# A change to a kernel

A Trainium2 kernel in raw Bass. Each change is traced through the code before it is run; then its result is given, and at the end why.

## The inputs

From the reference program:

~~~python
D_MODEL = 1024
BATCH = 1
SEQ = 512
DEPTH = 2
HEAD_DIM = 64
MEM_LEN = 256
NORM_EPS = 1e-6
Q_BLOCK = 128
NEG_INF = -1e30
FORCE_SCORE = 1e9
NSA_HEADS = 8
NSA_KV_HEADS = 2
NSA_GROUP = NSA_HEADS // NSA_KV_HEADS
NSA_CMP_LEN = 32
NSA_CMP_STRIDE = 16
NSA_SEL_LEN = 64
NSA_TOP_N = 8
NSA_WINDOW = 512
NSA_Q_BLOCK = 64
SWA_HEADS = 8
SWA_KV_HEADS = 2
SWA_GROUP = SWA_HEADS // SWA_KV_HEADS
SWA_WINDOW = 128
MLA_HEADS = 8
MLA_Q_RANK = 256
MLA_KV_RANK = 128
MLA_NOPE_DIM = 64
MLA_ROPE_DIM = 32
MLA_V_DIM = 64
ROPE_THETA = 10000.0
FOX_HEADS = 8
XA_HEADS = 4
N_BRANCH = 4
BRANCH_WIDTH = 512
D_FF = ((8 * D_MODEL + 3 * 256 - 1) // (3 * 256)) * 256
NSA_Q_COLS = NSA_HEADS * HEAD_DIM
NSA_KV_COLS = NSA_KV_HEADS * HEAD_DIM
SWA_Q_COLS = SWA_HEADS * HEAD_DIM
SWA_KV_COLS = SWA_KV_HEADS * HEAD_DIM
FOX_COLS = FOX_HEADS * HEAD_DIM
IN_COLS = sum(IN_SPLITS)
kernel_name = "hybrid_nsa_swa_mla_fox_gated_trunk"
~~~

The reference program's inputs, by name, type and shape:

~~~text
x: float32 [1, 512, 1024]
mem: float32 [1, 256, 1024]
positions: int32 [1, 512]
mix_norm_pre: float32 [2, 1024]
w_in: float32 [2, 1024, 4032]
nsa_cmp_w: float32 [2, 2, 32, 64, 64]
nsa_cmp_pe: float32 [2, 2, 32, 64]
swa_sinks: float32 [2, 8]
mla_q_norm: float32 [2, 256]
mla_w_q_up: float32 [2, 256, 768]
mla_kv_norm: float32 [2, 128]
mla_w_kv_up: float32 [2, 128, 1024]
fox_f_bias: float32 [2, 8]
w_branch: float32 [2, 4, 512, 1024]
w_gate: float32 [2, 4, 1024, 1024]
w_out: float32 [2, 1024, 1024]
mix_norm_post: float32 [2, 1024]
xa_norm_pre: float32 [2, 1024]
xa_mem_norm: float32 [2, 1024]
xa_w_q: float32 [2, 1024, 256]
xa_w_kv: float32 [2, 1024, 512]
xa_w_o: float32 [2, 256, 1024]
xa_norm_post: float32 [2, 1024]
ffn_norm_pre: float32 [2, 1024]
ffn_w_in: float32 [2, 1024, 5632]
ffn_w_out: float32 [2, 2816, 1024]
ffn_norm_post: float32 [2, 1024]
~~~

## The kernel

This version passes the check below. Parts that the changes do not touch are left out, as marked.

~~~python
import math
from contextlib import ExitStack
import concourse.bass as bass
import numpy as np
from concourse import mybir
from concourse.alu_op_type import AluOpType as ALU
F32 = mybir.dt.float32
F32R = mybir.dt.float32r
I32 = mybir.dt.int32
ACT = mybir.ActivationFunctionType
P = 128
S = 512
NT = S // P
# ... lines 14 to 19 left out
HD = 64
H = 8
KVH = 2
GROUP = H // KVH
# ... lines 24 to 26 left out
NC = (S - CMP_LEN) // CMP_STRIDE + 1
NCP = NC + 1
WINDOW = 128
ROT = 32
QR, KVR = 256, 128
# ... lines 32 to 37 left out
CREDIT = 2
RING = 4
# ... lines 40 to 44 left out
TURNED = slice(R_R, P)
def offsets(parts):
    at, out = 0, {}
# ... lines 48 to 54 left out
UB, NU = offsets(UNITS)
CHUNKS = [("misc", 1), ("nsa", 10), ("gate0", 8), ("swa", 6), ("br0", 8), ("gate1", 8), ("mla", 3),
          ("br1", 8), ("qup", 8), ("kvup", 8), ("gate2", 8), ("br2", 8), ("fox", 12), ("gate3", 8), ("br3", 8),
          ("wout", 8), ("xkv", 4), ("xq", 2), ("xo", 8), ("ffin", 2 * FK), ("ffout", KT)]
# ... lines 59 to 65 stand in the diff
IB, NIT = offsets(ITEMS)
OUTS = [("nsa", 4), ("swa", 8), ("mla", 8), ("fox", 8), ("xa", XH)]
OB, NOUT = offsets(OUTS)
GROUPED = [("cmp", 1), ("sel", 1), ("win", 1), ("swa", 1)]
KGB, NKG = offsets(GROUPED)
NORMS = [("mix_pre", KT), ("latent", 3), ("mix_post", KT), ("xa_pre", KT), ("xa_post", KT),
         ("ffn_pre", KT), ("ffn_post", KT)]
SQB, NSQ = offsets(NORMS)
NB_OF = {name: i for i, (name, _) in enumerate(NORMS)}
NNORM = len(NORMS)
ADDED = ("mix_post", "xa_post", "ffn_post")
# ... lines 77 to 83 left out
assert NU % 2 == 0 and NCH % 2 == 0 and NTN % 2 == 0 and NHD % 2 == 0, (NU, NCH, NTN, NHD)
# ... lines 85 to 95 left out
PJ_K = {"cmp": 4, "sel": 6, "win": 8, "swa": SWA_AT[4], "fox": 4, "xa": 2}
# ... lines 97 to 108 left out
class Pass:
    def __init__(self, name, grouped=False, slopes=False, sink=False, gate=None, filler=(), heads=H):
        self.name, self.grouped, self.slopes, self.sink = name, grouped, slopes, sink
        self.gate, self.filler, self.heads = gate, filler, heads
        self.steps = NT * heads
# ... lines 114 to 117 left out
    def split_at(self, n):
        done = self.done_at(n - 1)
        return -1 if n == 0 else done + 1 + (2 - done) % 4 * (self.rate <= 6)
    def copied_at(self, n):
        done = self.done_at(n)
        return done + 1 + (3 - done) % 4 * (self.rate <= 6)
# ... lines 124 to 136 left out
        return h // 2 if self.grouped else h
    def half(self, h):
        return slice(h % 2 * HD, (h % 2 + 1) * HD)
    def key_slot(self, h):
# ... lines 141 to 146 stand in the diff
def whole(name):
    return [(name, k) for k in range(dict(UNITS)[name])]
GATES_AHEAD = 5
SEL = Pass("sel", grouped=True, slopes=True, gate=1, filler=whole("gate0")[GATES_AHEAD:] + whole("swa")[:2])
WIN = Pass("win", grouped=True, slopes=True, gate=2, filler=whole("swa")[2:])
# ... lines 152 to 154 left out
XA = Pass("xa", heads=XH)
def build(nc, x, mem, positions, mix_norm_pre, w_in, nsa_cmp_w, nsa_cmp_pe, swa_sinks, mla_q_norm, mla_w_q_up,
# ... lines 157 to 159 left out
    with ctx:
        def sb(name, shape, dt=F32, stack=ctx):
            return stack.enter_context(nc.sbuf_tensor(name, shape, dt))
        def sem(name):
            return ctx.enter_context(nc.semaphore(name))
# ... lines 165 to 174 left out
        ident_r = sb("ident_r", [P, P], F32R)
# ... lines 176 to 184 left out
        f_bias = sb("f_bias", [H, L])
        head_sink = sb("head_sink", [P, L * H, 2])
        head_now = sb("head_now", [P, H, 2])
        evac_scale = sb("evac_scale", [P, 2, 12])
        pick = sb("pick", [P, H], F32R)
        with ExitStack() as norms:
            square_sum = sb("square_sum", [P, S], F32, norms)
        cum_rows = sb("cum_rows", [P, S], F32R)
        pair_next = sb("pair_next", [P, S])
        row_sees = sb("row_sees", [P, NT])
        gate_tanh = sb("gate_tanh", [P, NT, 3 * H])
        coef = sb("coef", [P, 3, NT, H])
        mean_sq = sb("mean_sq", [P, 2 * NT])
        mean_part = sb("mean_part", [P, NT])
        rstd = sb("rstd", [P, 2 * NT])
        rstd_hi = sb("rstd_hi", [P, 2 * NT], F32R)
        rstd_lo = sb("rstd_lo", [P, 2 * NT], F32R)
# ... lines 202 to 208 stand in the diff
        cmp_least = sb("cmp_least", [P, KVH, NT * GROUP])
        cmp_total = sb("cmp_total", [P, KVH, NT * GROUP])
        cmp_over = sb("cmp_over", [P, KVH, NT * GROUP])
        kg32 = sb("kg32", [HD, KVH * NCP + 8])[:, 0:KVH * NCP].rearrange("p (h c) -> p h c", h=KVH)
        x_spill = nc.dram_tensor("x_spill", (P, KT, S), F32, kind="Internal").ap()
        mem_hat = nc.dram_tensor("mem_hat", (P, KT, M), F32, kind="Internal").ap()
        acc = [ctx.enter_context(nc.psum_tensor(f"acc{k}", [P, S], F32)) for k in range(2)]
        scores = [ctx.enter_context(nc.psum_tensor(f"scores{k}", [P, S], F32)) for k in range(2)]
        turn = [ctx.enter_context(nc.psum_tensor(f"turn{k}", [P, S], F32)) for k in range(2)]
        o_acc = [ctx.enter_context(nc.psum_tensor(f"o_acc{k}", [P, S], F32)) for k in range(2)]
# ... lines 219 to 222 left out
        with ExitStack() as st:
            p_hi = sb("p_hi", [P, 2, S], F32R, st)
            p_lo = sb("p_lo", [P, 2, S], F32R, st)
            v_hi = sb("v_hi", [P, NT, BW], F32R, st)
            v_lo = sb("v_lo", [P, NT, BW], F32R, st)
            q_tile = sb("q_tile", [P, 4, S], F32R, st)
# ... lines 229 to 269 left out
        SUMS, RBC = scores[0], scores[1]
# ... lines 271 to 285 left out
        exped = sem("exped")
        turned = sem("turned")
        turn_high = sem("turn_high")
        turn_ready = sem("turn_ready")
        applied = sem("applied")
# ... lines 291 to 296 stand in the diff
        squared = sem("squared")
        summed = sem("summed")
        paired = sem("paired")
        pair_used = sem("pair_used")
# ... lines 301 to 411 left out
        def wait_apart(eng, signal, value):
            eng.wait_ge(signal, value)
# ... lines 414 to 443 left out
        def _(sp):
# ... lines 445 to 456 left out
            def slot(u, kts, cols):
                return w_f32[:, u % 2, 0:kts * cols].rearrange("p (k n) -> p k n", k=kts)
# ... lines 459 to 463 left out
            for l in range(L):
# ... lines 465 to 479 left out
                def gate(b):
# ... lines 481 to 493 left out
                for k in range(2):
                    u = UB["qup"] + k
                    sp.wait_ge(w_ready, unit_at(l, u, 0) + 1)
                    heads = slot(u, QR // P, 4 * P).rearrange("p k (h c) -> p k h c", h=4)
# ... lines 498 to 530 left out
        def _(pool):
# ... lines 532 to 584 left out
            def power(l, name):
                many = dict(NORMS)[name]
# ... lines 587 to 606 left out
            for l in range(L):
# ... lines 608 to 615 left out
                for cv in range(2):
                    pool.dma_start(pair_w[cv], nsa_cmp_w[l, cv].rearrange("(m p) d e -> (p d) m e", p=2)).then_inc(
                        pairs_raw, 16)
                    for half in range(2):
                        rows = slice(half * HD, (half + 1) * HD)
# ... lines 621 to 644 left out
        def _(act):
# ... lines 646 to 651 left out
            def evac(l, name, k, j, n, out_ap, in_ap=None, func=ACT.Copy, scale=1.0):
# ... lines 653 to 655 left out
                src = acc[c % 2][0:out_ap.shape[0], 0:out_ap.shape[-1]]
# ... lines 657 to 665 left out
            def square_chunk(l, name, c, src, scale=1.0):
# ... lines 667 to 673 left out
                nc.scalar.activation(squares[:, c % 2, :], src, ACT.Square, scale=scale).then_inc(squared, 1)
            def split_chunk(l, name, c, dst, src):
                act.wait_ge(split_in, l * NSI + (SIB[name] + c + 1))
                nc.scalar.activation(dst, src, ACT.Copy).then_inc(split_high, 1)
            def gained_chunk(l, name, c):
                dst = gained_hi[c] if name == "mix_pre" else h_hi[:, c, :]
# ... lines 680 to 685 left out
            def turn_high_part(l, name, n, k, dst, src):
                t = l * NTN + n + (TB[name] + k)
                act.wait_ge(turned, t + 3)
                nc.scalar.activation(dst, src, ACT.Copy).then_inc(turn_high, 1)
            def value_turns(l, name, count, rows, tiles):
                for n in range(count):
                    bank = turn[(TB[name] + n) % 2]
                    turn_high_part(l, name, 0, n, v_hi[0:rows, 0:tiles, n * P:(n + 1) * P],
                                   bank[0:rows, 0:tiles * P].rearrange("p (t f) -> p t f", t=tiles))
            def group_keys(l, ps, key_chunk=None):
                keys = S if ps else NCP
                act.wait_ge(scored, l * (4 * NHD) + (4 * HB[ps.name] if ps else 0) + 4 * NT)
                if ps is SEL:
                    act.wait_ge(cmp_scored, KVH * (l + 1))
                for kv in range(KVH):
                    for half in range(2):
                        src = proj[kv * HD:(kv + 1) * HD, key_chunk, :] if ps else kg32[:, kv, :]
                        ins = nc.scalar.activation(k_hi[half * HD:(half + 1) * HD, kv, 0:keys], src, ACT.Copy)
                ins.then_inc(kg_high, 1)
            def stage_nsa(l, n):
                wait_chunk_read(act, l, "nsa", 2 + n)
                for h in (2 * n, 2 * n + 1):
                    own = SEL.half(h)
# ... lines 709 to 711 left out
            def stage_queries(l, ps, n):
                for h in (2 * n, 2 * n + 1):
                    own = ps.half(h)
                    ins = nc.scalar.activation(q_tile[own, h % 4, :], proj[own, ps.q_chunk(n), :], ACT.Copy)
                ins.then_inc(q_high, 1)
            def pair_rows(cv):
                for half in range(2):
                    for kv in range(KVH):
                        src = proj[kv * HD:(kv + 1) * HD, PJ_K["cmp"] + cv, :]
# ... lines 721 to 725 left out
            def attend(l, ps, values, key_chunk=None):
                st = l * (4 * NHD) + 4 * HB[ps.name]
# ... lines 728 to 731 left out
                def copy_filler(n):
# ... lines 733 to 735 left out
                    elif name == "swa":
# ... lines 737 to 739 left out
                def stage(n):
                    act.wait_ge(scored, st + (4 * NT + span * (n - 1)))
                    if ps is MLA:
                        nc.scalar.activation(k_hi[0:HD, n % 2, :], proj[0:HD, PJ_KV + n, :], ACT.Copy)
                        nc.scalar.activation(q_hi[:, n % 2, :], proj[:, n, :], ACT.Copy).then_inc(q_high, 1)
                    elif ps.grouped:
                        stage_queries(l, ps, n)
                    else:
                        if ps is FOX and n < 2:
                            act.wait_ge(q_zero, l * 2 + 2)
                        own = ps.half(n)
                        if n % 2 == 0:
                            nc.scalar.activation(k_hi[:, n // 2 % 2, 0:keys], buf[:, PJ_K[ps.name] + n // 2, 0:keys],
# ... lines 753 to 758 stand in the diff
                    if ps.sink:
                        nc.scalar.activation(sink_exp[:, s % 4:s % 4 + 1], neg_max[:, s % 4:s % 4 + 1], ACT.Exp,
# ... lines 761 to 774 stand in the diff
                            act.wait_ge(head_done, l * NHD + (HB[ps.name] + h + 3))
                            nc.scalar.activation(y_hi[:, h // 2, :], y_nsa[:, h // 2, :], ACT.Copy).then_inc(out_high, 1)
                    elif ps.gate is None:
                        act.wait_ge(applied, st + (4 * h + 6))
                        nc.scalar.activation(y_hi[h % 2 * HD:(h % 2 + 1) * HD, h // 2, :], o_acc[h % 2][0:HD, :],
# ... lines 780 to 782 left out
                if ps is not SEL:
# ... lines 784 to 788 left out
                for s in range(ps.steps + 6):
                    for n in range(1, items):
                        if ps.staged_at(n) == s:
                            stage(n)
                    if s < ps.steps:
# ... lines 794 to 805 stand in the diff
                act.wait_ge(cmp_shifted, KVH * l + b + 1)
                for g in range(GROUP):
                    rows = cmp_rows[b].rearrange("p (t g) c -> p t g c", g=GROUP)[:, :, g, :]
                    ins = nc.scalar.activation(rows, rows, ACT.Exp, scale=-SEL.slope(GROUP * b + g))
                ins.then_inc(cmp_exped, 1)
            def compressed_high(l, b):
                act.wait_ge(s_mem_out, 16)
                turn_high_part(l, "cmp", 0, b, p_hi[:, b, :], turn[(TB["cmp"] + b) % 2][:, :])
            def compressed_out(l, b):
                for m in range(2):
                    act.wait_ge(cmp_applied, 2 * KVH * l + 2 * b + m + 1)
                    nc.scalar.activation(y_nsa[:, 2 * b + m, :], o_acc[m][:, :], ACT.Copy).then_inc(cmp_out, 1)
            def block_values(l):
                bank = turn[TB["v_cmp"] % 2]
                act.wait_ge(turned, l * NTN + TB["v_cmp"] + 3)
                act.wait_ge(vd_zero, 2 * l + 2)
                for g in range(GROUP):
                    rows = slice(g * NCP, (g + 1) * NCP)
                    ins = nc.scalar.activation(vd_hi[rows, :, g // 2, g % 2 * HD:(g % 2 + 1) * HD],
                                               bank[rows, 0:KVH * HD].rearrange("p (b d) -> p b d", b=KVH), ACT.Copy)
                ins.then_inc(turn_high, 1)
# ... lines 827 to 871 left out
            with nc.allow_non_contiguous_dma(reason="small inputs"):
                act.dma_start(pos_int[:, 0:S], positions[0:1, :].to_broadcast([P, S])).then_inc(s_pos, 16)
# ... lines 874 to 881 left out
            for c in range(KT):
                act.wait_ge(s_pe, c + 1)
                nc.scalar.activation(trunk[:, c, :], turn[c % 2][:, :], ACT.Copy).then_inc(s_act, 1)
            def memory_square(t):
                act.wait_ge(s_mem_in, 16)
                nc.scalar.activation(mem_t[:, t * MT * 2:(t + 1) * MT * 2, :].rearrange("p a b -> p (a b)"), mem_in[:, t, :],
                                     ACT.Square, accum_out=mem_ms[:, 0, t:t + 1]).then_inc(s_mem_square, 1)
# ... lines 889 to 1032 left out
        def _(pe):
# ... lines 1034 to 1159 left out
            def turn_bank(l, name, n, k):
                t = TB[name] + k
                if name in ("v_cmp", "v_mla"):
                    wait_apart(pe, turn_ready, l * NTN + n + (t + 1))
                else:
                    pe.wait_ge(turn_ready, l * NTN + n + (t + 1))
                return turn[t % 2]
            def value_turns(l, name, first, last, src, rows=P, tiles=NT):
                for n in range(first, last):
                    bank = turn_bank(l, name, 0, n)
                    for t in range(tiles):
                        ins = nc.tensor.transpose(bank[0:rows, t * P:(t + 1) * P], src(n, t), ident[:, :])
                    ins.then_inc(turned, 1)
            def attend(l, ps, values, then=None):
                st = l * (4 * NHD) + 4 * HB[ps.name]
# ... lines 1175 to 1179 left out
                def score(s):
                    h, i = divmod(s, NT)
                    k0, w = ps.keys(i)
                    if ps in (SEL, WIN):
                        if s == 0:
                            pe.wait_ge(keys_ready, 2 * l + 1 + (ps is WIN))
                    elif i == 0:
                        pe.wait_ge(qk_ready, l * NIT + (IB[ps.name] + ps.item(h) + 1))
                    pe.wait_ge(biased, st + (s + 1))
                    bank, q = scores[s % 2][:, 0:w], slice(i * P, (i + 1) * P)
                    k = [t[:, ps.key_slot(h), k0:k0 + w] for t in (k_hi, k_lo)]
                    if ps.grouped:
                        halves = q_tile[:, h % 4, q] if ps is SWA else query_half(h)[:, i, :]
                        nc.tensor.matmul(bank, halves, k[0], start=True, stop=False)
                        nc.tensor.matmul(bank, halves, k[1], start=False, stop=True).then_inc(scored, 1)
                        return
                    at = (h % 2, 2 + h % 2) if ps is MLA else (2 * (h % 2), 2 * (h % 2) + 1)
                    if ps is FOX:
                        nc.tensor.matmul(bank, pick[:, h:h + 1].to_broadcast([P, P]), cum_rows[:, k0:k0 + w],
                                         start=True, stop=False)
                    for n in range(3):
# ... lines 1201 to 1211 stand in the diff
                    n, w = ps.tiles(i)
                    t0 = ps.keys(i)[0] // P
                    v0 = (h // (H // KVH) if ps.grouped else h) * HD
                    if i == 0:
# ... lines 1216 to 1222 stand in the diff
                        for m in range(3):
                            product(o_acc[h % 2][0:HD, i * P:(i + 1) * P], vals, probs, 3 * t + m, 3 * n, applied)
                many = values[1]
                values[0](0, min(many, 2))
                filler_terms(0, ps.ahead)
                score(0)
                values[0](min(many, 2), many)
                for s in range(ps.steps + 2):
                    if s + 1 < ps.steps:
                        score(s + 1)
                    filler_terms(ps.ahead + ps.rate * s, ps.ahead + ps.rate * (s + 1))
                    if then is not None and s >= ps.steps:
                        then(s - ps.steps)
                    if 1 <= s <= ps.steps:
# ... lines 1237 to 1242 stand in the diff
                        h = GROUP * b + g
                        if i == 0 and g % 2 == 0:
                            pe.wait_ge(qk_ready, l * NIT + (IB["nsa"] + h // 2 + 1))
                        at = (i * GROUP + g) * NCP
                        for m, part in enumerate((k_hi, k_lo)):
                            ins = nc.tensor.matmul(scores[b][:, at:at + NCP], query_half(h)[:, i, :],
                                                   part[:, b, 0:NCP], start=(m == 0), stop=(m == 1))
                ins.then_inc(cmp_scored, 1)
            def block_values(l):
                bank = turn_bank(l, "v_cmp", 0, 0)
                pe.wait_ge(cmp_keys, 2 * l + 2)
                for kv in range(KVH):
                    ins = nc.tensor.transpose(bank[:, kv * HD:(kv + 1) * HD],
                                              vc_feat[:, kv, :, :].rearrange("p g c -> p (g c)"), ident[0:HD, 0:HD])
                ins.then_inc(turned, 1)
            def turn_compressed(l, b):
                bank = turn_bank(l, "cmp", 0, b)
# ... lines 1260 to 1262 left out
                ins.then_inc(turned, 1)
            def apply_compressed(l, b):
                pe.wait_ge(turn_ready, l * NTN + (TB["cmp"] + b + 3))
# ... lines 1266 to 1269 left out
            def branch_start(l, b):
                def first_terms(part):
                    name = f"br{b}"
                    if part == 0:
                        if b == 0:
                            wait_apart(pe, nsa_out, l * 4 + 3)
                        else:
                            wait_apart(pe, head_done, l * NHD + (HB[("swa", "mla", "fox")[b - 1]] + H))
# ... lines 1278 to 1283 left out
            def branch(l, b):
# ... lines 1285 to 1289 left out
                else:
                    wait_apart(pe, head_done, l * NHD + (HB[("swa", "mla", "fox")[b - 1]] + H + 2))
# ... lines 1292 to 1300 left out
            def when_split(l, name, rhs):
                waited = set()
                def of_chunk(kt):
                    if kt not in waited:
                        pe.wait_ge(split_ready, l * NSP + (SPB[name] + kt + 1))
                    waited.add(kt)
# ... lines 1307 to 1343 left out
            for l in range(L):
# ... lines 1345 to 1381 left out
                def mla_values(first, last):
                    for n in range(first, last):
                        bank = turn_bank(l, "v_mla", 0, n)
# ... lines 1385 to 1485 left out
        def _(dve):
# ... lines 1487 to 1502 left out
            def row_stats(l, name, width, between=(), early=None):
                at = l * NNORM + NB_OF[name] + 1
                added = name in ADDED
                if added:
                    part = l * len(ADDED) + ADDED.index(name) + 1
# ... lines 1508 to 1547 left out
            def latent_scaled(l, kt):
                name, c, bank = (("mlaq", 0, RBC), ("mlaq", 1, RBC), ("mlakv", 0, SUMS))[kt]
# ... lines 1550 to 1587 left out
            def turn_rest(l, name, n, k, dst, bank, high):
                t = l * NTN + n + (TB[name] + k)
                dve.wait_ge(turn_high, t + 1)
                nc.vector.tensor_tensor(dst, bank, high.bitcast(F32), ALU.subtract).then_inc(turn_ready, 1)
            def value_turns(l, name, count, rows, tiles):
                for n in range(count):
                    bank = turn[(TB[name] + n) % 2][0:rows, 0:tiles * P].rearrange("p (t f) -> p t f", t=tiles)
                    at = (slice(0, rows), slice(0, tiles), slice(n * P, (n + 1) * P))
                    turn_rest(l, name, 0, n, v_lo[at], bank, v_hi[at])
            def group_keys(l, ps, key_chunk=None):
# ... lines 1598 to 1600 left out
                own = [slice(kv * HD, (kv + 1) * HD) if ps else slice(0, HD) for kv in range(KVH)]
                for kv in range(KVH):
                    src = proj[own[kv], key_chunk, :] if ps else kg32[:, kv, :]
# ... lines 1604 to 1612 left out
            def stage_nsa(l, n):
                dve.wait_ge(q_high, l * NIT + (IB["nsa"] + n + 1))
                for h in (2 * n, 2 * n + 1):
                    own, other = SEL.half(h), SEL.half(h + 1)
# ... lines 1617 to 1620 left out
            def compressed_shift(l, b):
                at = KVH * l + b + 1
                rows, least = cmp_rows[b], cmp_least[:, b, :]
# ... lines 1624 to 1632 left out
                nc.vector.tensor_tensor(rows, rows, least.unsqueeze(2).to_broadcast([P, NT * GROUP, NCP]),
                                        ALU.subtract).then_inc(cmp_shifted, 1)
            def compressed_divide(l, b):
                at = KVH * l + b + 1
                rows, total, over = cmp_rows[b], cmp_total[:, b, :], cmp_over[:, b, :]
                dve.wait_ge(cmp_exped, at)
                nc.vector.tensor_reduce(total, rows, mybir.AxisListType.X, ALU.add).then_inc(cmp_sum, 1)
                dve.wait_ge(cmp_sum, at)
                nc.vector.reciprocal(over, total).then_inc(cmp_inverse, 1)
                dve.wait_ge(cmp_inverse, at)
                dve.wait_ge(ng_coef, l * 2 + 2)
                nc.vector.tensor_tensor(over.rearrange("p (t g) -> p t g", g=GROUP),
                                        over.rearrange("p (t g) -> p t g", g=GROUP),
                                        coef[:, 0, :, GROUP * b:GROUP * (b + 1)], ALU.mult).then_inc(cmp_gated, 1)
                dve.wait_ge(cmp_gated, at)
                nc.vector.tensor_tensor(rows, rows, over.unsqueeze(2).to_broadcast([P, NT * GROUP, NCP]),
                                        ALU.mult).then_inc(cmp_probs, 1)
            def compressed_rest(l, b):
                turn_rest(l, "cmp", 0, b, p_lo[:, b, :], turn[(TB["cmp"] + b) % 2][:, :], p_hi[:, b, :])
            def block_values(l):
                bank = turn[TB["v_cmp"] % 2]
                dve.wait_ge(turn_high, l * NTN + TB["v_cmp"] + 1)
                for g in range(GROUP):
                    rows, cols = slice(g * NCP, (g + 1) * NCP), slice(g % 2 * HD, (g % 2 + 1) * HD)
# ... lines 1657 to 1659 left out
                ins.then_inc(turn_ready, 1)
# ... lines 1661 to 1677 left out
            def stage_queries(l, ps, n):
                dve.wait_ge(q_high, l * NIT + (IB[ps.name] + n + 1))
                for h in (2 * n, 2 * n + 1):
                    own, other = ps.half(h), ps.half(h + 1)
# ... lines 1682 to 1684 left out
            def pair_rows(cv):
                for half in range(2):
                    for kv in range(KVH):
                        src = proj[kv * HD:(kv + 1) * HD, PJ_K["cmp"] + cv, :]
# ... lines 1689 to 1694 left out
            def attend(l, ps, values, key_chunk=None):
                st = l * (4 * NHD) + 4 * HB[ps.name]
# ... lines 1697 to 1699 left out
                def stage(n):
# ... lines 1701 to 1704 left out
                    if ps is MLA:
                        nc.vector.tensor_tensor(k_lo[0:HD, n % 2, :], proj[0:HD, PJ_KV + n, :],
                                                k_hi[0:HD, n % 2, :].bitcast(F32), ALU.subtract)
                        nc.vector.tensor_tensor(q_lo[:, n % 2, :], proj[:, n, :], q_hi[:, n % 2, :].bitcast(F32),
                                                ALU.subtract).then_inc(qk_ready, 1)
                    else:
                        own = ps.half(n)
                        if n % 2 == 0:
                            k = n // 2 % 2
                            nc.vector.tensor_tensor(k_lo[:, k, 0:keys], buf[:, PJ_K[ps.name] + n // 2, 0:keys],
                                                    k_hi[:, k, 0:keys].bitcast(F32), ALU.subtract)
                        at = 2 * (n % 2)
                        nc.vector.tensor_tensor(q_tile[own, at + 1, :], buf[own, n // 2, :],
                                                q_tile[own, at, :].bitcast(F32), ALU.subtract).then_inc(qk_ready, 1)
# ... lines 1719 to 1725 stand in the diff
                    nc.vector.tensor_tensor_reduce(
                        ring[:, s % RING, 0:w], scores[s % 2][:, 0:w], bias(ps, i), ps.slope(h),
                        head_now[:, h, 0:1] if ps.sink else NO_SINK, ALU.add, ALU.min,
                        neg_max[:, s % 4:s % 4 + 1]).then_inc(biased, 1)
                def divide(s):
                    h, i = divmod(s, NT)
                    c = slice(s % 4, s % 4 + 1)
                    dve.wait_ge(exped, st + (s + 1))
                    total = row_sum[:, c]
                    if ps.sink:
                        total = whole_sum[:, c]
                        nc.vector.tensor_tensor(total, row_sum[:, c], sink_exp[:, c], ALU.add).then_inc(sink_added, 1)
                        dve.wait_ge(sink_added, st + (s + 1))
# ... lines 1739 to 1749 stand in the diff
                    if ps.gate is None:
                        dve.wait_ge(out_high, l * NOUT + (OB[ps.name] + h + 1))
                        nc.vector.tensor_tensor(y_lo[rows, h // 2, :], src, y_hi[rows, h // 2, :].bitcast(F32),
# ... lines 1753 to 1762 stand in the diff
                                            ALU.subtract).then_inc(nsa_out, 1)
                if ps.grouped and ps is not SEL:
                    group_keys(l, ps, key_chunk)
                if ps.sink:
                    nc.vector.tensor_copy(head_now[:, :, :], head_sink[:, bass.ds(l * H, H), :])
                    dve.sem_inc(sink_added, 4 * HB[ps.name])
                if items:
# ... lines 1770 to 1780 stand in the diff
                        turn_rest(l, ps.name, 0, t, p_lo[0:rows, t % 2, 0:n * P],
                                  turn[(TB[ps.name] + t) % 2][0:rows, 0:n * P], p_hi[0:rows, t % 2, 0:n * P])
                    for n, (name, k) in enumerate(ps.filler):
                        if ps.split_at(n) + 1 == s:
                            next_unit(l, name, k, 0)
# ... lines 1786 to 1795 stand in the diff
                    for n in range(2):
                        c = CB[f"br{b}"] + 2 * k + n
                        i = 4 * j + 2 * k + n
                        wait_chunk(dve, l, f"br{b}", k, j, n)
                        if b == 0:
                            dve.wait_ge(x_saved, l * 16 + 16)
                            dst = trunk[:, bass.ds(i, 1), :]
                        else:
                            dst = work[:, n, :]
                        nc.vector.scalar_tensor_tensor(dst, wide[:, bass.ds(i, 1), :], 1.0, acc[c % 2][:, :], ALU.add,
                                                       ALU.mult).then_inc(acc_free[c % 2], 1)
                        if b > 0:
                            dve.wait_ge(acc_free[c % 2], free_at(l, c, 2, j) + 1)
                            m = trunk[:, bass.ds(i, 1), :]
                            nc.vector.tensor_tensor(m, m, dst, ALU.add).then_inc(merged, 1)
# ... lines 1811 to 1827 left out
            def rotate_key(l):
# ... lines 1829 to 1831 left out
                nc.vector.tensor_tensor(work[TURNED, 0, :], narrow[TURNED, :], cos_sin[TURNED, :],
                                        ALU.mult).then_inc(rope, 1)
# ... lines 1834 to 1836 left out
                nc.vector.tensor_tensor(narrow[R_R:R_END, :], work[R_R:R_END, 0, :], work[R_R:R_END, 1, :],
                                        ALU.add).then_inc(rope, 1)
                dve.wait_ge(rope, at + 3)
                nc.vector.tensor_copy(narrow[R_END:P, :], narrow[R_R:R_END, :]).then_inc(rope, 1)
            def rotated_queries(l):
                for k in range(2):
                    next_unit(l, "qup", k, 0)
                    for n in range(4):
                        c = 4 * k + n
                        wait_chunk(dve, l, "qup", k, 0, n)
                        nc.vector.scalar_tensor_tensor(proj[TURNED, c, :], acc[(CB["qup"] + c) % 2][TURNED, :],
                                                       -(HD + ROT) ** -0.5, cos_sin[TURNED, :], ALU.mult,
                                                       ALU.mult).then_inc(rope, 1)
# ... lines 1850 to 1858 left out
            for i in range(NT):
# ... lines 1860 to 1862 left out
                nc.vector.tensor_scalar(far, pos_row[:, 0:w], pc, None, ALU.subtract).then_inc(s_far, 1)
                nc.vector.tensor_scalar(far_cmp, pos_row[:, CMP_LEN - 1:S:CMP_STRIDE], pc, None,
                                        ALU.subtract).then_inc(s_far, 1)
                dve.wait_ge(s_far, 2 * i + 1)
                nc.vector.scalar_tensor_tensor(far, far, -1.0, far, ALU.mult, ALU.max).then_inc(s_dist, 1)
                dve.wait_ge(s_far, 2 * i + 2)
                nc.vector.scalar_tensor_tensor(far_cmp, far_cmp, -1.0, far_cmp, ALU.mult, ALU.max).then_inc(s_dist, 1)
            dve.wait_ge(s_angle, 1)
            nc.vector.tensor_copy(ang[r, 0, :], o_acc[1][r, :]).then_inc(s_dve, 1)
# ... lines 1872 to 1875 left out
            def reduced_angles():
                a, t = ang[r, 0, :], ang[r, 1, :]
                n = 1
                for many in (4096.0, 1.0):
                    dve.wait_ge(s_dve, n)
                    nc.vector.tensor_scalar(t, a, 1.0 / (TWO_PI * many), MAGIC, ALU.mult, ALU.add).then_inc(s_dve, 1)
# ... lines 1882 to 1899 left out
            for l in range(L):
# ... lines 1901 to 1928 left out
                def block_keys(l):
                    nc.vector.memset(kg32[:, :, NC:NCP], 0.0)
                    nc.vector.memset(vc_feat[:, :, :, NC:NCP], 0.0)
                    for cv in range(2):
                        dve.wait_ge(compressed, 2 * l + cv + 1)
                        for kv in range(KVH):
                            src = o_acc[cv][0:HD, kv * NCP:kv * NCP + NC]
# ... lines 1936 to 2042 left out
                def ff(j):
                    c = CB["ffin"]
                    gate, up = chunk_bank(c, j), chunk_bank(c + 1, j)
# ... lines 2046 to 2089 left out
~~~

## The check

Each version is built for the chip and then run in the instruction-level simulator with its race detector on. The run must end, and the outputs must be finite and agree with the reference within bounds. A version can fail by a data race, a semaphore race, a deadlock, NaN or inf, wrong values, a read of memory that it has not written, or a refusal by the build. The simulator fills memory that was never written with NaN and refuses most reads of bytes that still belong to an earlier tile.

## Change 1, to the kernel above

~~~diff
--- before.py
+++ after.py
@@ -59,7 +59,7 @@
 CB, NCH = offsets(CHUNKS)
 PASSES = [("sel", 8), ("win", 8), ("swa", 8), ("mla", 8), ("fox", 8), ("xa", XH)]
 HB, NHD = offsets(PASSES)
-TURNS = [("v_cmp", 1), ("cmp", 2), ("v_sel", 1), ("sel", 32), ("v_win", 1), ("win", 32),
+TURNS = [("v_cmp", 1), ("cmp", 2), ("v_sel", 1), ("sel", 40), ("v_win", 1), ("win", 40),
          ("v_swa", 1), ("swa", 32), ("v_mla", 4), ("mla", 32), ("v_fox", 4), ("fox", 32), ("v_xa", 2), ("xa", 16)]
 TB, NTN = offsets(TURNS)
 ITEMS = [("nsa", 4), ("swa", 4), ("mla", 8), ("fox", 8), ("xa", XH)]
@@ -141,6 +141,10 @@
         if self.grouped:
             return h // (H // KVH)
         return h % 2 if self.name == "mla" else h // 2 % 2
+    def slot(self, s):
+        return s + max((s - 2) // NT, 0) * (self.gate is not None)
+    def spread_slot(self, h):
+        return min(5 * h + 6, 5 * self.heads - 1)
     def staged_at(self, n):
         span = self.steps // dict(ITEMS)[self.name]
         return 0 if n == 1 else span * (n - 1) + 1
@@ -202,7 +206,10 @@
         half_neg = sb("half_neg", [P, 2 * NT])
         zero = sb("zero", [P, 1])
         neg_max = sb("neg_max", [P, 4])
-        row_sum = sb("row_sum", [P, 4])
+        row_sum = sb("row_sum", [P, 8])
+        gate_over = sb("gate_over", [P, 2, NT])
+        gate_hi = sb("gate_hi", [P, 2, NT], F32R)
+        gate_lo = sb("gate_lo", [P, 2, NT], F32R)
         sink_exp = sb("sink_exp", [P, 4])
         whole_sum = sb("whole_sum", [P, 4])
         over_sum = sb("over_sum", [P, 4])
@@ -291,6 +298,9 @@
         sink_added = sem("sink_added")
         inverted = sem("inverted")
         divided = sem("divided")
+        over_gated = sem("over_gated")
+        gate_high = sem("gate_high")
+        gate_split = sem("gate_split")
         out_high = sem("out_high")
         nsa_out = sem("nsa_out")
         head_done = sem("head_done")
@@ -753,6 +763,7 @@
                                                  ACT.Copy)
                         nc.scalar.activation(q_tile[own, 2 * (n % 2), :], buf[own, n // 2, :], ACT.Copy).then_inc(q_high, 1)
                 def probabilities(s):
+                    many = 4 if ps.gate is None else 8
                     h, i = divmod(s, NT)
                     w = ps.keys(i)[1]
                     act.wait_ge(biased, st + (s + 3))
@@ -761,14 +772,19 @@
                                              bias=head_now[:, h, 1:2])
                     nc.scalar.activation(ring[:, s % RING, 0:w], ring[:, s % RING, 0:w], ACT.Exp,
                                          bias=neg_max[:, s % 4:s % 4 + 1], scale=-1.0,
-                                         accum_out=row_sum[:, s % 4:s % 4 + 1]).then_inc(exped, 1)
+                                         accum_out=row_sum[:, s % many:s % many + 1]).then_inc(exped, 1)
                 def high(s):
                     n, rows = ps.tiles(s % NT)
                     act.wait_ge(applied, st + (s + 1))
                     if ps is SEL and s == 0:
                         act.wait_ge(cmp_applied, 2 * KVH * (l + 1))
-                    turn_high_part(l, ps.name, 0, s, p_hi[0:rows, s % 2, 0:n * P],
-                                   turn[(TB[ps.name] + s) % 2][0:rows, 0:n * P])
+                    at = ps.slot(s)
+                    turn_high_part(l, ps.name, 0, at, p_hi[0:rows, s % 2, 0:n * P],
+                                   turn[(TB[ps.name] + at) % 2][0:rows, 0:n * P])
+                def scale_rows(h):
+                    at = ps.spread_slot(h)
+                    turn_high_part(l, ps.name, 0, at, square_sum[h % 2 * HD:(h % 2 + 1) * HD, :],
+                                   turn[(TB[ps.name] + at) % 2][0:HD, :])
                 def out_high_part(h):
                     if ps is WIN:
                         if h % 2:
@@ -794,12 +810,14 @@
                         probabilities(s)
                     if 1 <= s <= ps.steps:
                         high(s - 1)
+                    if ps.gate is not None and 6 <= s and s % NT == 2:
+                        scale_rows(s // NT - 1)
                     for n, (name, k) in enumerate(ps.filler):
                         if ps.copied_at(n) == s:
                             copy_filler(n)
                         if ps.split_at(n) == s:
                             next_unit(l, name, k, 0)
-                    late = 8 if ps is WIN else 6
+                    late = 9 if ps is WIN else 6
                     if s >= late and (s - late) % 4 == 0 and (s - late) // 4 < ps.heads:
                         out_high_part((s - late) // 4)
             def compressed_exps(l, b):
@@ -1201,11 +1219,23 @@
                         product(bank, [q_tile[:, a, q] for a in at], k, n, 3, scored, ps is FOX)
                 def turn_probs(s):
                     n, w = ps.tiles(s % NT)
-                    bank = turn_bank(l, ps.name, 0, s)
-                    pe.wait_ge(divided, st + (s + 1))
+                    bank = turn_bank(l, ps.name, 0, ps.slot(s))
+                    if ps.gate is None:
+                        pe.wait_ge(divided, st + (s + 1))
+                    else:
+                        wait_apart(pe, exped, st + (s + 1))
                     for t in range(n):
                         ins = nc.tensor.transpose(bank[0:w, t * P:(t + 1) * P], ring[:, s % RING, t * w:(t + 1) * w],
                                                   ident[:, :])
+                    ins.then_inc(turned, 1)
+                def spread_scale(h):
+                    bank = turn_bank(l, ps.name, 0, ps.spread_slot(h))
+                    pe.wait_ge(gate_split, (2 * l + (ps is WIN)) * H + h + 1)
+                    for i in range(NT):
+                        for m, part in enumerate((gate_hi, gate_lo)):
+                            ins = nc.tensor.matmul(bank[0:HD, i * P:(i + 1) * P],
+                                                   part[:, h % 2, i:i + 1].to_broadcast([P, HD]), ident_r[:, :],
+                                                   start=(m == 0), stop=(m == 1))
                     ins.then_inc(turned, 1)
                 def apply(s):
                     h, i = divmod(s, NT)
@@ -1216,7 +1246,7 @@
                         pe.wait_ge(head_done, l * NHD + (HB[ps.name] + h + 1))
                     if ps is SEL and s == 0:
                         pe.wait_ge(cmp_out, 2 * KVH * (l + 1))
-                    pe.wait_ge(turn_ready, l * NTN + (TB[ps.name] + s + 3))
+                    pe.wait_ge(turn_ready, l * NTN + (TB[ps.name] + ps.slot(s) + 3))
                     for t in range(n):
                         vals = [x_[0:w, t0 + t, v0:v0 + HD] for x_ in (v_hi, v_lo)]
                         probs = [x_[0:w, s % 2, t * P:(t + 1) * P] for x_ in (p_hi, p_lo)]
@@ -1237,6 +1267,10 @@
                         turn_probs(s - 1)
                     if s >= 2:
                         apply(s - 2)
+                    if ps.gate is not None and s >= 6 and s % NT == 2:
+                        spread_scale(s // NT - 1)
+                if ps.gate is not None:
+                    spread_scale(ps.heads - 1)
             def compressed_scores(l, b):
                 for i in range(NT):
                     for g in range(GROUP):
@@ -1719,7 +1753,8 @@
                 def bias_scores(s):
                     h, i = divmod(s, NT)
                     w = ps.keys(i)[1]
-                    dve.wait_ge(turned, l * NTN + (TB[ps.name] + max(s - RING + CREDIT, 0) + 1))
+                    free = ps.slot(s - RING) + CREDIT if s >= RING else max(s - RING + CREDIT, 0)
+                    dve.wait_ge(turned, l * NTN + (TB[ps.name] + free + 1))
                     due = dve.to_reg(st + (4 * NT + s + 1))
                     dve.wait_ge(s_masked, 3 * NT)
                     dve.wait_ge(scored, due)
@@ -1739,11 +1774,26 @@
                     nc.vector.reciprocal(over_sum[:, c], total).then_inc(inverted, 1)
                     dve.wait_ge(inverted, st + (s + 1))
                     p = ring[:, s % RING, 0:ps.keys(i)[1]]
-                    if ps.gate is None:
-                        nc.vector.tensor_scalar(p, p, over_sum[:, c], None, ALU.mult).then_inc(divided, 1)
-                    else:
-                        nc.vector.tensor_scalar(p, p, over_sum[:, c], coef[:, ps.gate, i, h:h + 1], ALU.mult,
-                                                ALU.mult).then_inc(divided, 1)
+                    nc.vector.tensor_scalar(p, p, over_sum[:, c], None, ALU.mult).then_inc(divided, 1)
+                def head_scale(h):
+                    done = (2 * l + (ps is WIN)) * H + h + 1
+                    own = gate_over[:, h % 2, :]
+                    dve.wait_ge(exped, st + (4 * h + 4))
+                    nc.vector.reciprocal(over_sum[:, :], row_sum[:, h % 2 * NT:(h % 2 + 1) * NT]).then_inc(inverted, 1)
+                    dve.wait_ge(inverted, st + (h + 1))
+                    nc.vector.tensor_tensor(own, over_sum[:, :], coef[:, ps.gate, :, h], ALU.mult).then_inc(over_gated, 1)
+                    dve.wait_ge(over_gated, done)
+                    nc.vector.tensor_copy(gate_hi[:, h % 2, :], own).then_inc(gate_high, 1)
+                    dve.wait_ge(gate_high, done)
+                    nc.vector.tensor_tensor(gate_lo[:, h % 2, :], own, gate_hi[:, h % 2, :].bitcast(F32),
+                                            ALU.subtract).then_inc(gate_split, 1)
+                def head_scaled(h):
+                    rows, t = slice(h % 2 * HD, (h % 2 + 1) * HD), TB[ps.name] + ps.spread_slot(h)
+                    dve.wait_ge(turn_high, l * NTN + (t + 1))
+                    dve.wait_ge(applied, st + (4 * h + 6))
+                    dve.wait_ge(head_done, l * NHD + (HB[ps.name] + h + 1))
+                    nc.vector.tensor_tensor(pair_next[rows, :], o_acc[h % 2][0:HD, :], square_sum[rows, :],
+                                            ALU.mult).then_inc(turn_ready, 1)
                 def out(h):
                     rows = slice(h % 2 * HD, (h % 2 + 1) * HD)
                     src = o_acc[h % 2][0:HD, :]
@@ -1753,10 +1803,10 @@
                                                 ALU.subtract).then_inc(head_done, 1)
                         return
                     dst = y_nsa[rows, h // 2, :]
-                    dve.wait_ge(applied, st + (4 * h + 6))
+                    dve.wait_ge(turn_ready, l * NTN + (TB[ps.name] + ps.spread_slot(h) + 3))
                     if ps is SEL:
                         dve.wait_ge(cmp_out, 2 * KVH * l + h // 2 + 1)
-                    nc.vector.tensor_tensor(dst, src, dst, ALU.add).then_inc(head_done, 1)
+                    nc.vector.tensor_tensor(dst, pair_next[rows, :], dst, ALU.add).then_inc(head_done, 1)
                 def nsa_rest(c):
                     dve.wait_ge(out_high, l * NOUT + (OB["nsa"] + c + 1))
                     nc.vector.tensor_tensor(y_lo[:, c, :], y_nsa[:, c, :], y_hi[:, c, :].bitcast(F32),
@@ -1770,11 +1820,14 @@
                     stage(0)
                 if ps is not SEL:
                     value_turns(l, *values)
-                for s in range(ps.steps + 6):
+                for s in range(ps.steps + (6 if ps.gate is None else 7)):
                     if s < ps.steps:
                         bias_scores(s)
                     if 1 <= s <= ps.steps:
-                        divide(s - 1)
+                        if ps.gate is None:
+                            divide(s - 1)
+                        elif s % NT == 0:
+                            head_scale(s // NT - 1)
                     if 2 <= s <= ps.steps + 1:
                         t = s - 2
                         n, rows = ps.tiles(t % NT)
@@ -1786,10 +1839,16 @@
                     for n in range(1, items):
                         if ps.staged_at(n) + (n > 1) == s:
                             stage(n)
-                    if s >= 7 and (s - 7) % 4 == 0 and (s - 7) // 4 < ps.heads:
-                        out((s - 7) // 4)
-                    if ps is WIN and s >= 13 and (s - 13) % 8 == 0:
-                        nsa_rest((s - 13) // 8)
+                    if ps.gate is not None and s >= 7 and (s - 7) % 4 == 0 and (s - 7) // 4 < ps.heads:
+                        head_scaled((s - 7) // 4)
+                    late = 7 if ps.gate is None else 8
+                    if s >= late and (s - late) % 4 == 0 and (s - late) // 4 < ps.heads:
+                        out((s - late) // 4)
+                    if ps is WIN and s >= 14 and (s - 14) % 8 == 0:
+                        nsa_rest((s - 14) // 8)
+                if ps.gate is not None:
+                    dve.sem_inc(inverted, ps.steps - ps.heads)
+                    dve.sem_inc(divided, ps.steps)
             def branch(l, b):
                 def body(k, j):
                     next_unit(l, f"br{b}", k, j)
~~~

### Trace

1. Hunks in order.
- `TURNS`: `sel` and `win` go from 32 to 40 turns, so `NTN` grows by 16.
- `slot` and `spread_slot`: new turn numbering for gated passes.
- Buffers: `row_sum` has 8 columns; `gate_over`, `gate_hi` and `gate_lo` are new.
- Semaphores: `over_gated`, `gate_high`, `gate_split`.
- ACT: `probabilities` picks column `s % many`; `high` uses `ps.slot(s)`; `scale_rows` writes `square_sum`; WIN `late` becomes 9.
- PE: `turn_probs` uses the slot and waits on `exped`; `spread_scale` is new; `apply` waits on the slot.
- DVE: `bias_scores` waits on the slot; `head_scale` and `head_scaled` are new; `out` reads `pair_next`; the loop has 7 tail trips; `nsa_rest` runs one trip later; closing `sem_inc`s are added.

2. Numbering. `slot(s) = s + max((s-2)//4, 0)` gives slot(5)=5, slot(6)=7, slot(9)=10, slot(10)=12, slot(29)=35, slot(30)=37, slot(31)=38. `spread_slot(h) = min(5h+6, 39)` gives 6, 11, ..., 36, 39. Together they cover 0..39 once each, matching the 40 in `TURNS`. `NTN` stays even, so the assert holds.

3. PE issue order. Trip s=6 does `turn_probs(5)` (slot 5), `apply(4)`, `spread_scale(0)` (slot 6). Trip 7 does `turn_probs(6)` (slot 7). Trip 30 does `turn_probs(29)` (slot 35), then `spread_scale(6)` (slot 36). Trip 32 does slot 38, and `spread_scale(ps.heads - 1)` after the loop does slot 39. `turned` therefore rises in slot order.

4. ACT issue order. Trip 6: `high(5)` at slot 5, then `scale_rows(0)` at slot 6. Trip 7: `high(6)` at slot 7. Trip 34: `scale_rows(7)` at slot 39, inside `range(38)`. The order agrees with PE.

5. Ring reuse. For s=8, `free = slot(4) + 2 = 6`, so the wait is `turned >= TB + 7`. With the starting offset of 2 implied by `turn_high_part`'s `t + 3`, that means slot 4 is finished. For s=10, slot(6)+3 = 10 means slot 7 is finished. The ring entry is free in both cases.

6. DVE consumer side of the turns. The diff changes `high`, `turn_probs` and `apply` to the slot. Does it change `turn_rest` in `attend`? One hunk ends at original line 1780 with `t = s - 2` and `n, rows = ps.tiles(t % NT)`. The next begins at 1786. The lines between are printed in the kernel and stay: `turn_rest(l, ps.name, 0, t, p_lo[0:rows, t % 2, 0:n * P], turn[(TB[ps.name] + t) % 2][0:rows, 0:n * P], ...)`. So DVE still uses t as its turn number, with `dve.wait_ge(turn_high, t + 1)` inside.

7. For t=0..5, slot(t)=t, so the first six steps agree. At DVE trip 8, t=6. The probabilities are in slot 7, bank `turn[(TB+7) % 2]`. DVE waits for `turn_high >= l*NTN + TB + 7`, which `scale_rows(0)` (slot 6) already supplies, and reads `turn[(TB+6) % 2]`, the other bank.

8. Can anything else order that read behind `high(6)`, which writes `p_hi[0:rows, 0, ...]`? DVE trip 8 issues `bias_scores(8)`, whose waits are `turned`, `s_masked` and `scored`; none is raised by `high(6)`. `head_scale(1)` then waits on `exped >= st + 8`, raised by `probabilities(7)`. In ACT trip 7 `probabilities(7)` comes before `high(6)`, so this wait does not cover `high(6)` either. Trip 7's `head_scaled(0)` waits `turn_high` for slot 6 and `applied >= st + 6`, again earlier than `high(6)`. ACT's write of `p_hi[:, 0]` and DVE's read of it are left unordered.

9. The PSUM bank as well. `head_scaled(0)` raises `turn_ready` to TB + 9 (7 finished turns plus the offset of 2). PE `turn_probs(7)` is slot 8 and `turn_bank` waits for TB + 9, already met. Its transposes write `turn[(TB+8) % 2]`, the same bank that DVE's `turn_rest(6)` reads. Its other wait, `exped >= st + 8`, is the one DVE passes in `head_scale(1)`. Nothing puts the PE write after the DVE read. The Trainium skill's PSUM page says two engines in one bank and quadrant at once raise a collision error with no arbitration.

10. Consequence for values. Even with lucky timing, `p_lo` becomes another bank's contents minus `p_hi`, so `apply(6)` adds wrong low parts. The drift grows: at t=10, slot 12 against wait 10, same parity but two turns early. Counts still total 40 increments of `turn_ready` per pass, in one DVE queue, so this omission does not by itself produce a hang.

11. Head scaling. `row_sum` columns `h % 2 * NT` onward match `s % 8`. `over_sum[:, :]` is [P,4] and `coef[:, ps.gate, :, h]` is [P,4]. `gate_hi[:, h % 2]` is rewritten at trip 4h+12, after trip 4h+7 waited on the turn copied from its reader. `inverted` gains 8 + 24 = 32 per pass and `divided` gains 32, keeping the later `st` bases true.

12. `spread_scale`: each 128-column group does `start` then immediately accumulates its second part, so clearing the bank's bits in the next group's start loses no pending sum. Operands are F32R on both sides and the output is 64 partitions of a 2 KiB bank.

13. `square_sum` is released before `cum_rows` is allocated, so they may share bytes. Could the new writes destroy live `cum_rows`? The latent norm belongs to MLA, after WIN and before FOX. Where `cum_rows` is filled and which buffers that norm uses are left out, so this stays undecided and carries no weight.

14. Tail. `out(7)` is DVE trip 36, ACT's last WIN output copy is trip 37, `nsa_rest(3)` is DVE trip 38 within `range(39)`. PE's `then` at trip 32, if it is `branch_start(l, 0)`, needs `nsa_rest(2)` at DVE trip 30, which depends on turns issued by PE trip 30 or earlier. No cycle appears.

15. Ranking. The stale number in DVE's `turn_rest` is met in the first SEL pass of layer 0, at step 6. It leaves the `p_hi` read/write and the turn-bank read/write with no wait between them on any schedule. Wrong values would follow, but only in the outputs at the end. The race detector is expected to stop at the unordered access first.

Verdict before the run: it fails with a data race (chance of passing: 2 in 100).

### Result

The version failed with a data race.

~~~text
PsumBankConflict: PSUM bank conflict (core 0): DVE READ(turn0) and the earlier PE WRITE(turn0) both use PSUM bank 4, partitions 0-31, and nothing orders them: the earlier instruction is PE instruction #732 and engine DVE is only synchronized with PE instructions through #709.
Prior Instruction I-6385 :  PE Matmult out=[dt.float32@turn0_set+384:[[512, 128], [1, 128]]] in=[dt.float32@ident_set:[[128, 128], [1, 128]], dt.float32@ring_set+1920:[[2048, 128], [1, 128]]] start_tensor_calc=True stop_tensor_calc=True is_transpose=True tile_size=(128, 128) tile_position=(0, 0)  update:S[turned]++1
Current Instruction I-19408 : DVE TensorTensor wait:S[turn_high]>=11 out=[dt.float32r@p_lo_set:[[1024, 128], [1, 384]]] in=[dt.float32@turn0_set:[[512, 128], [1, 384]], dt.float32@p_hi_set:[[1024, 128], [1, 384]]] op=AluOpType.subtract  update:S[turn_ready]++1
~~~

## Trying a fix

Steps 6 and 9 found it. `S[turn_high]>=11` is TB 4 plus stale turn 6 plus 1; I-19408 reads `turn0`, 384 columns. I-6385, from `ring_set+1920`, is step 7's transpose in slot 8, also `turn0`. DVE's `turn_rest` needs `ps.slot(t)` for count and bank.

~~~diff
--- before.py
+++ after.py
@@ -1832,6 +1832,7 @@
                         t = s - 2
                         n, rows = ps.tiles(t % NT)
-                        turn_rest(l, ps.name, 0, t, p_lo[0:rows, t % 2, 0:n * P],
-                                  turn[(TB[ps.name] + t) % 2][0:rows, 0:n * P], p_hi[0:rows, t % 2, 0:n * P])
+                        at = ps.slot(t)
+                        turn_rest(l, ps.name, 0, at, p_lo[0:rows, t % 2, 0:n * P],
+                                  turn[(TB[ps.name] + at) % 2][0:rows, 0:n * P], p_hi[0:rows, t % 2, 0:n * P])
                     for n, (name, k) in enumerate(ps.filler):
                         if ps.split_at(n) + 1 == s:
~~~

DVE now waits for step 6 at `turn_high >= 12` and reads `turn1`; `turn_ready` for slot 7 then orders the bank's next writer. DVE finishes slots 5, 6, 7 in the order of PE and ACT, and ungated passes keep their numbers. No count or space changes. The remaining risk is a hidden fault in `square_sum`, which may share bytes with `cum_rows`, or in left-out users of `pair_next`; a pass is still more likely. Chance of passing: 82 in 100.

The patched version passed the check.

The run confirms that the version with DVE's `turn_rest` on `ps.slot(t)` passes the whole check; it was not run on a chip. The patch cures the fault: wait and bank again name the turn that ACT copied. It adds no other wait and gives up no part of the change. The doubt about `square_sum` and `pair_next` rests on left-out lines; the pass shows no fault from them in the simulator.

## Why change 1 failed

The rule is that a turn's number fixes both its bank and its count, so every engine that handles the turn must use the same number. Before the change, step and turn number were equal on PE, ACT and DVE. The rule against unordered engines on one bank is the message's and the Trainium skill's PSUM page's: the chip does not arbitrate, it raises an error, and colliding readers mostly get wrong data. A chip run would be harmed.

The trace in hindsight. The forecast of a data race was right, and by the right cause. Steps 6, 7 and 9 decided it, and they hold.

Step 8's unordered `p_hi` access follows from the printed waits, but the message does not name it; the repaired index removes it as well.

Step 13 rested on left-out lines. The patched version keeps the same use of `square_sum` and passes, so in the simulator that doubt did no harm. The reasoning in steps 11, 12 and 14 also concerns code that the patched version keeps.

To carry over. When a change renumbers turns over alternating banks and counting semaphores, check every engine that indexes or waits by the old number, here PE, ACT and DVE. Compute wait value and bank for the first step where old and new numbers differ.
